# Prefetch of the output-projection operands during the last head's projection, with a new rotation of the weight slots

A Trainium2 kernel in Tile, reviewed for correctness before it was run.

## The reference

~~~python
import jax, jax.numpy as jnp
from jax import lax
import numpy as np
D_MODEL = 1024
BATCH = 1
SEQ = 1024
DEPTH = 1
N_MIXERS = 2
N_HGRN_LAYERS = (DEPTH + N_MIXERS - 1) // N_MIXERS
N_ATTN_LAYERS = (DEPTH - 1 + N_MIXERS - 1) // N_MIXERS
HGRN_HEAD_DIM = 128
HGRN_HEADS = D_MODEL // HGRN_HEAD_DIM
HGRN_CHUNK = 64
ATTN_HEADS = 16
ATTN_HEAD_DIM = D_MODEL // ATTN_HEADS
DILATED_GROUPS = ((128, 1), (512, 4), (2048, 16))
N_GROUPS = len(DILATED_GROUPS)
ATTN_BLOCK = 128
MLP_HIDDEN = 4 * D_MODEL
NORM_EPS = 1e-6
kernel_name = "hybrid_hgrn2_dilated_attn_trunk"
def _rmsnorm(x, gain):
    xf = x.astype(jnp.float32)
    y = xf * lax.rsqrt(jnp.mean(xf * xf, axis=-1, keepdims=True) + NORM_EPS)
    return (y * gain.astype(jnp.float32)).astype(x.dtype)
def _hgrn2_chunk_scan(q, k, v, log_f):
    b, s, h, dk = q.shape
    dv = v.shape[-1]
    nc = s // HGRN_CHUNK
    def to_chunks(t):
        return t.reshape(b, nc, HGRN_CHUNK, h, t.shape[-1]).transpose(1, 0, 3, 2, 4)
    causal = jnp.tril(jnp.ones((HGRN_CHUNK, HGRN_CHUNK), dtype=bool))
    def step(state, inp):
        qi, ki, vi, gi = inp
        cum = jnp.cumsum(gi, axis=2)
        o_inter = jnp.einsum('bhtk,bhkv->bhtv', qi * jnp.exp(cum), state)
        diff = cum[:, :, :, None, :] - cum[:, :, None, :, :]
        decay = jnp.exp(jnp.where(causal[:, :, None], diff, -jnp.inf))
        scores = jnp.einsum('bhtk,bhtsk,bhsk->bhts', qi, decay, ki)
        o_intra = jnp.einsum('bhts,bhsv->bhtv', scores, vi)
        last = cum[:, :, -1:, :]
        k_dec = ki * jnp.exp(last - cum)
        new_state = (jnp.exp(last[:, :, 0, :])[..., None] * state
                     + jnp.einsum('bhsk,bhsv->bhkv', k_dec, vi))
        return new_state, o_inter + o_intra
    init = jnp.zeros((b, h, dk, dv), jnp.float32)
    _, o = lax.scan(step, init, (to_chunks(q), to_chunks(k), to_chunks(v), to_chunks(log_f)))
    return o.transpose(1, 0, 3, 2, 4).reshape(b, s, h, dv)
def _hgrn2_mixer(h, w_in, lower_bound, out_norm, w_out):
    b, s, _ = h.shape
    proj = h @ w_in
    q, f, i, g = jnp.split(proj, 4, axis=-1)
    ff = f.astype(jnp.float32)
    lb = lower_bound.astype(jnp.float32)
    log_f = jnp.logaddexp(jnp.log(lb), jnp.log1p(-lb) + jax.nn.log_sigmoid(ff))
    k = (1.0 - lb) * jax.nn.sigmoid(-ff)
    qf = jax.nn.silu(q.astype(jnp.float32)) * (HGRN_HEAD_DIM ** -0.5)
    heads = lambda t: t.reshape(b, s, HGRN_HEADS, HGRN_HEAD_DIM)
    o = _hgrn2_chunk_scan(heads(qf), heads(k), heads(i.astype(jnp.float32)), heads(log_f))
    o = o * lax.rsqrt(jnp.mean(o * o, axis=-1, keepdims=True) + NORM_EPS)
    o = o.reshape(b, s, D_MODEL) * out_norm.astype(jnp.float32) * jax.nn.silu(g.astype(jnp.float32))
    return o.astype(h.dtype) @ w_out
def _banded_causal_attention(q, k, v, reach):
    n, l, h, dh = q.shape
    blk = ATTN_BLOCK
    nb = -(-l // blk)
    lp = nb * blk
    qb = jnp.pad(q, ((0, 0), (0, lp - l), (0, 0), (0, 0))).reshape(n, nb, blk, h, dh)
    pad_kv = ((0, 0), (blk, lp - l), (0, 0), (0, 0))
    kp = jnp.pad(k, pad_kv).reshape(n, nb + 1, blk, h, dh)
    vp = jnp.pad(v, pad_kv).reshape(n, nb + 1, blk, h, dh)
    kb = jnp.concatenate([kp[:, :-1], kp[:, 1:]], axis=2)
    vb = jnp.concatenate([vp[:, :-1], vp[:, 1:]], axis=2)
    bidx = jnp.arange(nb)[:, None, None]
    qpos = bidx * blk + jnp.arange(blk)[None, :, None]
    kpos = (bidx - 1) * blk + jnp.arange(2 * blk)[None, None, :]
    dist = qpos - kpos
    mask = (kpos >= 0) & (dist >= 0) & (dist <= reach)
    s = jnp.einsum('nbqhd,nbkhd->nbhqk', qb, kb).astype(jnp.float32) * (dh ** -0.5)
    s = jnp.where(mask[None, :, None], s, -jnp.inf)
    lse = jax.nn.logsumexp(s, axis=-1)
    p = jnp.exp(s - lse[..., None])
    o = jnp.einsum('nbhqk,nbkhd->nbqhd', p.astype(v.dtype), vb).astype(jnp.float32)
    o = o.reshape(n, lp, h, dh)[:, :l]
    lse = lse.transpose(0, 1, 3, 2).reshape(n, lp, h)[:, :l]
    return o, lse
def _dilated_group(q, k, v, dilation, reach):
    b, s, h, dh = q.shape
    l = s // dilation
    def split(t):
        return t.reshape(b, l, dilation, h, dh).transpose(0, 2, 1, 3, 4).reshape(b * dilation, l, h, dh)
    o, lse = _banded_causal_attention(split(q), split(k), split(v), reach)
    o = o.reshape(b, dilation, l, h, dh).transpose(0, 2, 1, 3, 4).reshape(b, s, h, dh)
    lse = lse.reshape(b, dilation, l, h).transpose(0, 2, 1, 3).reshape(b, s, h)
    return o, lse
def _dilated_attention_mixer(h, w_qkv, w_out):
    b, s, _ = h.shape
    proj = (h @ w_qkv).reshape(b, s, N_GROUPS, 3, ATTN_HEADS, ATTN_HEAD_DIM)
    outs, lses = [], []
    for g, (window, dilation) in enumerate(DILATED_GROUPS):
        o, lse = _dilated_group(proj[:, :, g, 0], proj[:, :, g, 1], proj[:, :, g, 2],
                                dilation, window // dilation)
        outs.append(o)
        lses.append(lse)
    weights = jax.nn.softmax(jnp.stack(lses, axis=0), axis=0)
    o = jnp.sum(weights[..., None] * jnp.stack(outs, axis=0), axis=0)
    return o.reshape(b, s, D_MODEL).astype(h.dtype) @ w_out
def _squared_relu_mlp(h, w1, w2):
    a = jax.nn.relu(h @ w1)
    return (a * a) @ w2
def setup_inputs(seed: int = 0) -> dict:
    key = jax.random.key(seed)
    ks = jax.random.split(key, 13)
    nrm = lambda k, shape: jax.random.normal(k, shape, jnp.float32)
    d = D_MODEL
    return {
        "x": nrm(ks[0], (BATCH, SEQ, d)),
        "norm_mix": 1.0 + 0.02 * nrm(ks[1], (DEPTH, d)),
        "norm_mlp": 1.0 + 0.02 * nrm(ks[2], (DEPTH, d)),
        "norm_final": 1.0 + 0.02 * nrm(ks[3], (d,)),
        "hgrn_w_in": nrm(ks[4], (N_HGRN_LAYERS, d, 4 * d)) * d ** -0.5,
        "hgrn_lower_bound": 0.5 * nrm(ks[5], (N_HGRN_LAYERS, d)),
        "hgrn_out_norm": 1.0 + 0.02 * nrm(ks[6], (N_HGRN_LAYERS, d)),
        "hgrn_w_out": nrm(ks[7], (N_HGRN_LAYERS, d, d)) * d ** -0.5,
        "attn_w_qkv": nrm(ks[8], (N_ATTN_LAYERS, d, N_GROUPS * 3 * d)) * d ** -0.5,
        "attn_w_out": nrm(ks[9], (N_ATTN_LAYERS, d, d)) * d ** -0.5,
        "mlp_w1": nrm(ks[10], (DEPTH, d, MLP_HIDDEN)) * d ** -0.5,
        "mlp_w2": nrm(ks[11], (DEPTH, MLP_HIDDEN, d)) * MLP_HIDDEN ** -0.5,
    }
def reference(x, norm_mix, norm_mlp, norm_final, hgrn_w_in, hgrn_lower_bound, hgrn_out_norm,
              hgrn_w_out, attn_w_qkv, attn_w_out, mlp_w1, mlp_w2):
    lb_all = jnp.cumsum(jax.nn.softmax(hgrn_lower_bound.astype(jnp.float32), axis=0), axis=0)
    lb_all = lb_all - lb_all[0]
    for layer in range(DEPTH):
        j = layer // N_MIXERS
        h = _rmsnorm(x, norm_mix[layer])
        if layer % N_MIXERS == 0:
            mix = _hgrn2_mixer(h, hgrn_w_in[j], lb_all[j], hgrn_out_norm[j], hgrn_w_out[j])
        else:
            mix = _dilated_attention_mixer(h, attn_w_qkv[j], attn_w_out[j])
        x = x + mix
        x = x + _squared_relu_mlp(_rmsnorm(x, norm_mlp[layer]), mlp_w1[layer], mlp_w2[layer])
    return _rmsnorm(x, norm_final)
_drawn_inputs = setup_inputs
def setup_inputs(seed=0):
    import zlib
    import numpy as np
    out = dict(_drawn_inputs(seed))
    spreads = {}
    factors = {'norm_mix': 3.256, 'norm_mlp': 10.342, 'norm_final': 9.034, 'hgrn_out_norm': 4.951}
    for name, (base, spread) in spreads.items():
        noise = np.random.default_rng([zlib.crc32(name.encode()), seed]).standard_normal(out[name].shape)
        drawn = base * np.exp(spread * noise) if base else spread * noise
        out[name] = __import__('jax').numpy.asarray(drawn.astype(out[name].dtype))
    for name, factor in factors.items():
        out[name] = (out[name] * factor).astype(out[name].dtype)
    return out
~~~

## The kernel before

This version passed the check below.

Parts that the change does not touch are left out, as marked.

~~~python
from contextlib import ExitStack
import concourse.bass as bass
import concourse.tile as tile
from concourse import mybir
from concourse._compat import with_exitstack
from concourse.masks import make_identity
F32 = mybir.dt.float32
F32R = mybir.dt.float32r
U8 = mybir.dt.uint8
AF = mybir.ActivationFunctionType
ALU = mybir.AluOpType
AX = mybir.AxisListType
PSUM = bass.MemoryType.PSUM
P = 128
D = 1024
T = 1024
NH = 8
NC = T // P
KB = D // P
HID = 4096
NHB = HID // P
NU = NHB // 4
EPS = 1e-6
LEVELS = (1, 2, 4, 8, 16, 32, 64)
LEAF = 32
SPACING = 1730.0
LAST_SPACING = 1800.0
AHEAD = 6
WARM = 60
@with_exitstack
def trunk(ctx: ExitStack, tc: tile.TileContext, x, gains, masks, gfin, w_in, w_out, w1, w2, out):
    nc = tc.nc
    pool = ctx.enter_context(tc.tile_pool(name="keep", bufs=1))
    dram = ctx.enter_context(tc.tile_pool(name="dram", bufs=1, space=bass.MemoryType.DRAM))
    dp = ctx.enter_context(tc.tile_pool(name="right", bufs=1, side="right"))
    psum = ctx.enter_context(tc.tile_pool(name="psum", bufs=4, space=PSUM))
    E = mybir.EngineType
# ... lines 38 to 41 left out
    ident = pool.tile([P, P], F32, name="ident")
    make_identity(nc, ident)
    gn = pool.tile([P, 4, 8], F32, name="gn")
    mk = pool.tile([P, 8, LEAF], U8, name="mk")
    neghalf = pool.tile([P, 8], F32, name="neghalf")
    nc.gpsimd.memset(neghalf, -0.5)
    def mslot(i, shape, name, dt=F32):
        return pool.tile(shape, dt, name=name, tag=f"m{i}")
    def hslot(half, kb, name):
        return pool.tile([P, 2, 512], F32R, name=name, tag=f"hT{half}{kb}")
    def dslot(i, shape, name, dt=F32):
        return dp.tile(shape, dt, name=name, tag=f"d{i}")
    hc = {}
    R = {}
    SUMS = {"t1": (0, 0), "t3": (1, 0), "t2": (1, 2), "t4": (0, 2)}
    def block_sums():
        for k in range(2):
            nc.vector.tensor_tensor(R[0, k], R[0, k], R[1, k], ALU.subtract)
        for k in range(2):
            nc.vector.tensor_tensor(R[1, k], R[1, 2 + k], R[1, k], ALU.subtract)
        for k in range(2):
            nc.vector.scalar_tensor_tensor(R[1, 2 + k], R[0, k], -1.0, R[1, 2 + k], op0=ALU.mult, op1=ALU.subtract)
        for k in range(2):
            nc.vector.scalar_tensor_tensor(R[0, 2 + k], R[1, 2 + k], -1.0, R[0, 2 + k], op0=ALU.mult, op1=ALU.subtract)
    def split_sum(n):
        half, k0 = SUMS[n]
        for kb in range(4):
            r = R[half, k0 + kb // 2][:, kb % 2]
            if n == "t4":
                t = hslot(1, kb, f"ht4{kb}")
            else:
                t = dslot(("t1", "t2", "t3").index(n) * 4 + kb, [P, 2, 512], f"h{n}{kb}", F32R)
            hc[n, kb] = t
            nc.scalar.activation(t[:, 0], r, AF.Copy)
            nc.vector.tensor_tensor(t[:, 1], r, t[:, 0].bitcast(F32), ALU.subtract)
    xs = [dslot(tb, [P, D], f"x{tb}") for tb in range(NC)]
    def load_x(tb):
        nc.sync.dma_start(xs[tb], x[tb * P:(tb + 1) * P, :])
    def rstd_of(ss, eps, width, tag):
        r = pool.tile([P, width], F32, name=f"rs_{tag}", tag=f"rs{width}", bufs=8 if width == 1 else 2)
        nc.gpsimd.tensor_scalar(r, ss, eps, None, op0=ALU.add)
        nc.gpsimd.tensor_tensor(r, r, neghalf[:, :width], ALU.pow)
        return r
    warm = psum.tile([P, 512], F32, name="warm", tag="d")
    for _ in range(WARM):
        nc.tensor.transpose(warm[:, :P], ident, ident)
    PLAIN = 2
    ORDER = (("X", "a", "B11"), ("Z", "b", "B21"), ("X", "s2", "t2"), ("Y", "s1", "t1"),
             ("X", "s3", "t3"), ("Y", "s4", "B22"), ("X", "d", "t4"))
    jobs = [(n, m) for n in range(2 * NH) for m in ("abcd" if n < PLAIN else ("a", "b", "s1", "s2", "s3", "s4", "d"))]
    index = {j: i for i, j in enumerate(jobs)}
    raws = {}
    split = {}
    def load_raw(n):
        if n < 2 * NH:
            two = [mslot(2 * (n % 2) + i, [P, 2, 512], f"raw{n}{i}") for i in range(2)]
            for i in range(2):
                nc.sync.dma_start(two[i], w_in[n, i])
            raws[n] = {"a": two[0][:, 0], "c": two[0][:, 1], "b": two[1][:, 0], "d": two[1][:, 1]}
    def add(out_, a, b):
        nc.vector.tensor_tensor(out_, a, b, ALU.add)
    def ensure(count):
        while len(split) < min(count, len(jobs)):
            i = len(split)
            n, m = jobs[i]
            r = raws[n]
            if m == "s1":
                add(r["a"], r["a"], r["c"])
                add(r["c"], r["c"], r["d"])
            if m == "s2":
                add(r["c"], r["a"], r["d"])
            if m == "s4":
                add(r["c"], r["c"], r["b"])
            src = r[{"s1": "c", "s2": "c", "s4": "c", "s3": "a"}.get(m, m)]
            w = mslot(4 + i % 8, [P, 2, 512], f"w{n}{m}", F32R)
            step = P if i < 1 else 512
            for c in range(0, 512, step):
                o = slice(c, c + step)
                nc.scalar.activation(w[:, 0, o], src[:, o], AF.Copy)
                nc.vector.tensor_tensor(w[:, 1, o], src[:, o], w[:, 0, o].bitcast(F32), ALU.subtract)
            split[i] = w
            if m == "d":
                load_raw(n + 2)
    def weight(n, m):
        i = index[n, m]
        ensure(i + 1)
        return split[i]
    def norm_stats(src, tb, scratch):
        ss = pool.tile([P, 1], F32, name=f"ss{tb}", tag="ss", bufs=8)
        nc.scalar.activation(scratch, src, AF.Square, scale=D ** -0.5, accum_out=ss)
        return rstd_of(ss, EPS, 1, f"n{tb}")
    def norm_scale(hn, src, r, on_act=False):
        if on_act:
            nc.scalar.activation(hn, src, AF.Copy, scale=r[:, 0:1])
        else:
            nc.vector.tensor_scalar(hn, src, r[:, 0:1], None, op0=ALU.mult)
    BLOCKS = (("B11", "B21"), ("B12", "B22"))
    def transposed(which, half, kb, hn):
        ps = psum.tile([P, 4, P], F32, name=f"tr{which}{half}{kb}", tag="s")
        for j in range(4):
            nc.tensor.transpose(ps[:, j, :], hn[j][:, kb * P:(kb + 1) * P], ident)
        name = BLOCKS[half][kb // 4]
        t = hc[name, kb % 4] = hslot(half, kb, f"h{which}{name}{kb}")
        return ps.rearrange("p a b -> p (a b)"), gn[:, which, kb:kb + 1], t
    hooks = []
# ... lines 147 to 158 left out
    def next_unit():
        u = units[0]
        if isinstance(u, tuple) and u not in complete:
            return False
        units.pop(0)
# ... lines 164 to 166 left out
    def pump(ns):
        owed[0] += ns
        while units and owed[0] >= spacing[0] and next_unit():
            owed[0] -= spacing[0]
        owed[0] = min(owed[0], spacing[0])
    def pass_unit(h, step):
        while h >= 0 and (h, step) not in passed:
            next_unit()
    def drain_units(left=0):
# ... lines 176 to 178 left out
    z_d = [dram.tile([P, T], F32, name=f"zd{h}") for h in range(NH - 1)]
    with tc.tile_pool(name="scan", bufs=1) as sp:
        for tb in range(4):
            load_x(tb)
        nc.scalar.dma_start(gn, gains)
        load_raw(0)
        for tb in range(4, NC):
            load_x(tb)
        load_raw(1)
        mf = sp.tile([P, 8, LEAF], F32, name="mf", tag="e", bufs=2)
        nc.scalar.dma_start(mf, masks)
        Ac = sp.tile([P, NC, LEAF], F32, name="Ac")
        lb = pool.tile([P, 8], F32, name="lb")
        lo = pool.tile([P, 8], F32, name="lbe")
        nc.vector.tensor_tensor(lb, gn[:, 3, :], gn[:, 3, :], ALU.subtract)
        nc.scalar.activation(lb, lb, AF.Exp)
        nc.vector.reciprocal(lo, lb)
        nc.vector.tensor_tensor(lo, lb, lo, ALU.mult)
        nc.vector.tensor_tensor(lb, lo, lo, ALU.subtract)
        omlb = pool.tile([P, 8], F32, name="omlb")
        nc.vector.tensor_scalar(omlb, lb, -1.0, 1.0, op0=ALU.mult, op1=ALU.add)
        qs = pool.tile([P, 8], F32, name="qs")
        nc.vector.tensor_scalar(qs, omlb, P ** -0.5, None, op0=ALU.mult)
        gz = pool.tile([P, 8], F32, name="gz")
        nc.vector.tensor_scalar(gz, gn[:, 2, :], -P ** 0.5, None, op0=ALU.mult)
        junk = sp.tile([P, D], F32, name="junk", tag="vT")
# ... lines 205 to 212 left out
        def value(half, k):
            shape, name = [P, 2, 512], f"R{half}{k}"
            if (half, k) in ((0, 0), (0, 1), (1, 0)):
                return dslot(8 + 2 * half + k, shape, name)
            tag = {(1, 1): "AT", (0, 2): "kt", (0, 3): "S", (1, 2): "oz", (1, 3): "v"}[half, k]
            return sp.tile(shape, F32, name=name, tag=tag)
        def transposes_1(half):
            def one(kb):
                flat, g, t = transposed(0, half, kb, xs[4 * half:4 * half + 4])
                nc.scalar.activation(t[:, 0], flat, AF.Copy, scale=g)
                nc.vector.scalar_tensor_tensor(t[:, 1], flat, g, t[:, 0].bitcast(F32), op0=ALU.mult, op1=ALU.subtract)
                if kb % 2 == 0:
                    R[half, kb // 2] = value(half, kb // 2)
# ... lines 226 to 230 left out
        for _ in range(3):
            hook()
        hooks += [lambda tb=tb: stats_1(tb) for tb in range(4, NC)]
        hooks += [lambda tb=tb: norm_scale(xs[tb], xs[tb], rs[tb]) for tb in range(4, NC)]
        hooks += [lambda: None] * 3 + transposes_1(1)
        def halves(a, m):
            return a.rearrange("p (n two m) -> p n two m", two=2, m=m)
        def carry_q(q, f, m):
            n = T // (2 * m)
# ... lines 240 to 253 left out
        def tiles(h, tl, *names):
            for n in names:
                if n not in tl:
                    pass_unit(h - shapes[n][1], "all" if n == "q" else n)
                    tl[n] = sp.tile(shapes[n][0], F32, name=f"{n}{h}", tag=n, bufs=shapes[n][1])
        def part(h, name):
            return sp.tile([P, 512], F32, name=f"{name}{h}", tag="e", bufs=2)
        HALF = [slice(0, 512), slice(512, 1024)]
        def q_part(h, tl, first, src):
            tiles(h, tl, "q", "qd")
            qd = tl["qd"][:, first // LEAF:(first + src.shape[1]) // LEAF, :LEAF]
            pv = src.rearrange("p (n l) -> p n l", l=LEAF)
            nc.scalar.activation(qd, pv, AF.Sigmoid)
            nc.vector.scalar_tensor_tensor(qd, qd, qs[:, h:h + 1], pv, op0=ALU.mult, op1=ALU.mult)
        def f_half(h, tl, half, src, sign):
            tiles(h, tl, "k", "f")
            f, k = tl["f"][:, HALF[half]], tl["k"][:, HALF[half]]
            nc.scalar.activation(f, src, AF.Sigmoid, scale=sign)
            nc.scalar.activation(k, src, AF.Sigmoid, scale=-sign)
        def f_bound(h, f):
            nc.vector.tensor_scalar(f, f, omlb[:, h:h + 1], lb[:, h:h + 1], op0=ALU.mult, op1=ALU.add)
        def g_half(h, tl, half, src, sign):
            tiles(h, tl, "sg")
            sig = part(h, f"sig{half}")
            sg = tl["sg"][:, HALF[half]]
            nc.scalar.activation(sig, src, AF.Sigmoid, scale=sign)
            if sign > 0:
                nc.vector.scalar_tensor_tensor(sg, src, -1.0, sig, op0=ALU.mult, op1=ALU.mult)
            else:
                nc.vector.tensor_tensor(sg, sig, src, ALU.mult)
        def plain_pair(h, tl, j, half):
            for r in range(2):
                p_ = psum.tile([P, 512], F32, name=f"pp{h}{j}{half}{r}", tag="d")
                for k in range(2):
                    w = weight(2 * h + j, "abcd"[2 * r + k])
                    for kb in range(4):
# ... lines 290 to 293 left out
                        if kb == 2 or (j, half, r, k) == (0, 0, 0, 0):
                            i = index[2 * h + j, "abcd"[2 * r + k]]
                            ensure(min(i + 3, 4 * PLAIN) if half == 0 else i + 4)
                        pump(650.0)
                if (j, r) == (0, 0):
                    q_part(h, tl, 512 * half, p_)
                elif j == 0:
                    f_half(h, tl, half, p_, 1.0)
                    f_bound(h, tl["f"][:, HALF[half]])
                elif r == 0:
                    tiles(h, tl, "vT")
                    nc.scalar.activation(tl["vT"][:, HALF[half]], p_, AF.Copy)
                else:
                    g_half(h, tl, half, p_, 1.0)
        def pair(h, tl, j):
            n = 2 * h + j
            bank = {}
            for i, (b, m, src) in enumerate(ORDER):
                first = b not in bank
                if first:
                    bank[b] = psum.tile([P, 512], F32, name=f"p{b}{n}", tag="d")
                p_ = bank[b]
                w = weight(n, m)
                for kb in range(4):
                    c = slice(kb * P, (kb + 1) * P)
                    t = hc[src, kb]
                    split_mm(p_, w[:, 0, c], w[:, 1, c], t[:, 0], t[:, 1], first and kb == 0, kb == 3,
                             skip_group_check=True)
                    if kb == 1:
                        ensure(index[n, m] + AHEAD)
                    pump(650.0)
                if m in ("a", "s2", "s4", "b"):
                    name = "q" if j == 0 else "vT"
                    tiles(h, tl, name)
                    half = int(m in ("s2", "s4"))
                    dst = tl[name][:, HALF[half]]
                    if m in ("a", "s2"):
                        nc.scalar.activation(dst, p_, AF.Copy)
                    else:
                        add(dst, dst, p_)
                        if j == 0 and half:
                            q_part(h, tl, 0, tl["q"])
                elif m == "s1":
                    e = part(h, f"e{j}")
                    nc.scalar.activation(e, p_, AF.Copy)
                elif m == "s3":
                    add(e, e, p_)
                    (f_half, g_half)[j](h, tl, 1, e, -1.0)
                else:
                    (f_half, g_half)[j](h, tl, 0, p_, -1.0)
                    if j == 0:
                        f_bound(h, tl["f"])
        def prefixes(tl):
            q, f, qd = tl["q"], tl["f"], tl["qd"]
            qb = q.rearrange("p (n l) -> p n l", l=LEAF)
            nc.vector.tensor_tensor(qb, qd[:, :, :LEAF], f.rearrange("p (n l) -> p n l", l=LEAF), ALU.mult)
            nc.scalar.activation(qd[:, :, 32:48], qb[:, :, 1::2], AF.Copy)
            carry_q(q, f, 1)
            q4 = q.rearrange("p (n b j) -> p n b j", b=8, j=4)
            f4 = f.rearrange("p (n b j) -> p n b j", b=8, j=4)
            x1 = qd[:, :, 48:64].rearrange("p n (b j) -> p n b j", j=2)
            x0 = qd[:, :, 64:80].rearrange("p n (b j) -> p n b j", j=2)
            nc.scalar.activation(x1, q4[:, :, :, 2:4], AF.Copy)
            nc.vector.tensor_tensor(x0, q4[:, :, :, 2:4], f4[:, :, :, 1:2].to_broadcast([P, 32, 8, 2]), ALU.mult)
        def scan_units(h, tl):
            q, k, f = tl["q"], tl["k"], tl["f"]
            st = {}
            def free(*names):
                passed.update((h, n) for n in names)
            def small():
                pss = []
                for g in range(2):
                    ps = psum.tile([P, 4, 80], F32, name=f"lv{h}_0_{g}", tag="s")
                    pss.append(ps)
# ... lines 368 to 386 left out
            def prefixes_2():
                qe = st["qe"] = sp.tile([P, T // LEAF, 80], F32, name=f"qe{h}", tag="qd", bufs=1)
                q8 = q.rearrange("p (n b j) -> p n b j", b=4, j=8)
                nc.scalar.activation(qe[:, :, :16].rearrange("p n (b j) -> p n b j", j=4), q8[:, :, :, 4:8], AF.Copy)
                carry_q(q, f, 4)
                q16, f16 = (a.rearrange("p (n b j) -> p n b j", b=2, j=16) for a in (q, f))
                x1, x0 = (qe[:, :, c:c + 16].rearrange("p n (b j) -> p n b j", j=8) for c in (16, 32))
                nc.scalar.activation(x1, q16[:, :, :, 8:16], AF.Copy)
                nc.vector.tensor_tensor(x0, q16[:, :, :, 8:16], f16[:, :, :, 7:8].to_broadcast([P, 32, 2, 8]), ALU.mult)
            def middle():
                ps = psum.tile([P, NC, 48], F32, name=f"lv{h}_4", tag="s")
# ... lines 398 to 403 left out
                carry(8)
                for i, j, lo in ((4, 4, 0), (5, 8, 16), (6, 8, 32)):
                    odd = [a.rearrange("p c (b two j) -> p c b two j", two=2, j=j)[:, :, :, 1, :]
                           for a in (Ac, mk[:, i:i + 1, :])]
                    pv = ps[:, :, lo:lo + 16].rearrange("p c (b j) -> p c b j", j=j)
                    nc.vector.copy_predicated(odd[0], odd[1].to_broadcast([P, NC, 16 // j, j]), pv)
                free("qd")
            def leaf(m, i):
                def run():
                    ps = psum.tile([P, NC, LEAF], F32, name=f"lv{h}_{m}", tag="s")
                    for c in range(NC):
                        for b in range(P // LEAF):
                            s = slice(c * P + b * LEAF, c * P + (b + 1) * LEAF)
                            nc.tensor.matmul(ps[b * LEAF:(b + 1) * LEAF, c, :], k[:, s], q[:, s],
                                             start=True, stop=True)
                    carry(m)
                    nc.vector.copy_predicated(Ac, mk[:, i:i + 1, :].to_broadcast([P, NC, LEAF]), ps)
                    if m == LEAF // 2:
                        for b in range(P // LEAF):
                            r = slice(b * LEAF, (b + 1) * LEAF)
                            nc.scalar.activation(AT[r, :, r], Ac[r, :, :], AF.Copy)
                return run
            def carry(m):
                carry_q(q, f, m)
                carry_k(k, f, m)
                if m == 64:
                    tot = st["tot"] = sp.tile([P, NC], F32, name=f"tot{h}", tag="tot", bufs=2)
                    fv = halves(f, m)
                    nc.vector.tensor_tensor(tot, fv[:, :, 0, m - 1], fv[:, :, 1, m - 1], ALU.mult)
                else:
                    carry_f(f, m)
            def big(m):
                def run():
                    ps = psum.tile([P, NC // 2, m], F32, name=f"lv{h}_{m}", tag="s")
                    for c in range(NC):
                        for s0 in range(0, P, 2 * m):
                            s = slice(c * P + s0, c * P + s0 + m)
# ... lines 441 to 443 left out
                    for s0 in range(0, P, 2 * m):
                        for par in range(2):
                            nc.scalar.activation(AT[s0:s0 + m, par::2, s0 + m:s0 + 2 * m],
                                                 ps[s0 + m * par:s0 + m * (par + 1)], AF.Copy)
                    carry(m)
                return run
            def kt():
                t = st["kt"] = sp.tile([P, NC - 1, P], F32, name=f"kt{h}", tag="kt")
                for g in range(2):
                    ps = psum.tile([P, 4, P], F32, name=f"kt{h}{g}", tag="s")
                    for j in range(4):
                        c = 4 * g + j
                        if c < NC - 1:
                            nc.tensor.transpose(ps[:, j, :], k[:, c * P:(c + 1) * P], ident)
                    n = 4 - g
                    nc.scalar.activation(t[:, 4 * g:4 * g + n, :], ps[:, :n, :], AF.Copy)
                free("k", "f")
            def vt():
                v = st["v"] = sp.tile([P, NC, P], F32, name=f"v{h}", tag="v")
                for g in range(2):
                    ps = psum.tile([P, 4, P], F32, name=f"vt{h}{g}", tag="s")
                    for j in range(4):
                        c = 4 * g + j
                        nc.tensor.transpose(ps[:, j, :], tl["vT"][:, c * P:(c + 1) * P], ident)
                    nc.scalar.activation(v[:, 4 * g:4 * g + 4, :], ps, AF.Copy)
                free("vT")
            def kv():
                S = st["S"] = sp.tile([P, NC - 1, P], F32, name=f"S{h}", tag="S")
                v = st["v"]
                for g in range(2):
                    ps = psum.tile([P, 4, P], F32, name=f"kv{h}{g}", tag="s")
# ... lines 475 to 478 left out
                    for j in range(n):
                        c = 4 * g + j
                        if c == 0:
                            nc.vector.tensor_copy(S[:, 0, :], ps[:, 0, :])
                        else:
                            nc.vector.scalar_tensor_tensor(S[:, c, :], S[:, c - 1, :], st["tot"][:, c:c + 1],
                                                           ps[:, j, :], op0=ALU.mult, op1=ALU.add)
            def o_unit():
                v = st["v"]
                z = st["z"] = sp.tile([P, NC, P], F32, name=f"z{h}", tag="oz")
                ss = sp.tile([P, NC], F32, name=f"zs{h}", tag="zs", bufs=2)
                st["o"] = []
                for g in range(2):
                    ps = psum.tile([P, 4, P], F32, name=f"o{h}{g}", tag="s")
# ... lines 493 to 499 left out
                    for j in range(4):
                        c = 4 * g + j
                        nc.scalar.activation(z[:, c, :], ps[:, j, :], AF.Square, accum_out=ss[:, c:c + 1])
                st["r"] = rstd_of(ss, P * EPS, NC, f"z{h}")
                free("all")
            def z_unit():
                for c in range(NC):
                    nc.scalar.activation(st["z"][:, c, :], st["o"][c // 4][:, c % 4, :], AF.Copy,
                                         scale=st["r"][:, c:c + 1])
            def zt():
                z = tl["sg"]
                for a in range(2):
                    ps = psum.tile([P, 4, P], F32, name=f"zt{h}{a}", tag="s")
                    for j in range(4):
                        nc.tensor.transpose(ps[:, j, :], st["z"][:, 4 * a + j, :], ident)
                    o = HALF[a]
                    nc.vector.scalar_tensor_tensor(z[:, o], ps.rearrange("p a b -> p (a b)"), gz[:, h:h + 1], z[:, o],
                                                   op0=ALU.mult, op1=ALU.mult)
                    if h < NH - 1:
                        nc.sync.dma_start(z_d[h][:, o], z[:, o])
                free("sg")
            return ([None] * (6 if h == 0 else 3) + [small, None, None] + [middle, None, leaf(16, 7)]
                    + [big(32), big(64), None, kt, ("values", h), vt, kv, None, o_unit, z_unit, None, zt])
        heads = {0: {}}
        tl = heads[0]
        plain_pair(0, tl, 0, 0)
        plain_pair(0, tl, 1, 0)
        while hooks:
            hook()
        in_order.close()
        block_sums()
        for n in ("t1", "t3", "t2"):
            split_sum(n)
        AT = sp.tile([P, NC, P], F32, name="AT", tag="AT")
        nc.gpsimd.memset(AT, 0.0)
        plain_pair(0, tl, 0, 1)
        prefixes(tl)
        units.extend(scan_units(0, tl))
        plain_pair(0, tl, 1, 1)
        split_sum("t4")
        complete.add(("values", 0))
        for h in range(1, NH):
            tl = heads[h] = {}
            pair(h, tl, 0)
            prefixes(tl)
            units.extend(scan_units(h, tl))
            if h == NH - 1:
                spacing[0] = LAST_SPACING
            pair(h, tl, 1)
            complete.add(("values", h))
        zh, wo = {}, {}
        items = [("z", half, h) for half in (0,) for h in range(NH - 1)] + [("w", 0, h) for h in range(NH)]
        items += [("z", 1, h) for h in range(NH - 1)] + [("w", 1, h) for h in range(NH)]
        item_no = [0]
        def place(what, half, h):
            if what == "z":
                return hslot(half, (h, (h + 4) % 8)[half], f"zh{half}{h}")
            return dslot((h, (8, 9, 10, 11, 0, 1, 2, 3)[h])[half], [P, 2, 512], f"wo{half}{h}", F32R)
        def split_value(t, src):
            nc.scalar.activation(t[:, 0], src, AF.Copy)
            nc.vector.tensor_tensor(t[:, 1], src, t[:, 0].bitcast(F32), ALU.subtract)
        def fetch(what, half, lo, hi):
            for h0 in range(lo, hi, 2):
                raw = mslot(item_no[0] % 4, [P, 2, 512], f"i{what}{half}{h0}")
                item_no[0] += 1
                for i in range(min(2, hi - h0)):
                    h = h0 + i
                    src = z_d[h][:, HALF[half]] if what == "z" else w_out[h * P:(h + 1) * P, HALF[half]]
                    nc.sync.dma_start(raw[:, i], src)
                for i in range(min(2, hi - h0)):
                    h = h0 + i
                    t = (zh if what == "z" else wo)[half, h] = place(what, half, h)
                    split_value(t, raw[:, i])
        xs = [mslot(4 + tb, [P, D], f"xr{tb}") for tb in range(NC)]
        def proj_out(tbs, dh, hs, after=None):
            o = HALF[dh]
            for tb in tbs:
                c = slice(tb % 4 * P, (tb % 4 + 1) * P)
                p_ = psum.tile([P, 512], F32, name=f"op{dh}{tb}{hs[0]}", tag="d")
                for i, h in enumerate(hs):
                    z, w = zh[tb // 4, h], wo[dh, h]
                    split_mm(p_, z[:, 0, c], z[:, 1, c], w[:, 0, o0], w[:, 1, o0], i == 0, i == len(hs) - 1)
                    pump(650.0)
                add(xs[tb][:, o], xs[tb][:, o], p_)
                if after:
                    after(tb)
        o0 = slice(0, 512)
        A, B = range(NC // 2), range(NC // 2, NC)
        last = NH - 1
        fetch("z", 0, 0, last)
        fetch("w", 0, 0, last)
        for tb in range(NC):
            load_x(tb)
        proj_out(A, 0, range(last))
        fetch("z", 1, 0, last)
        fetch("w", 0, last, NH)
        proj_out(B, 0, range(last))
        fetch("w", 1, 0, 4)
        drain_units()
        for half in range(2):
            t = zh[half, last] = place("z", half, last)
            split_value(t, heads[last]["sg"][:, HALF[half]])
        proj_out(A, 0, (last,))
        proj_out(B, 0, (last,))
        fetch("w", 1, 4, NH)
    SEQ = (("X", "a", "B11"), ("Y", "s1", "t1"), ("X", "s2", "t2"), ("Y", "s4", "B22"),
           ("X", "s3", "t3"), ("Z", "b", "B21"), ("X", "d", "t4"))
    NS = len(SEQ)
    BANK = {"X": "d", "Y": "s", "Z": "s"}
    cp = ctx.enter_context(tc.tile_pool(name="mlp", bufs=1, reuse_waits="tile"))
    x1 = [dram.tile([P, D], F32, name=f"xd{tb}") for tb in range(NC)]
    act_d = {(n, u): dram.tile([P, 2, 512], F32, name=f"ad{n}{u}") for _, _, n in SEQ for u in range(NU)}
    def slot(k, shape, name, dt=F32):
        return cp.tile(shape, dt, name=name, tag=f"c{k}")
    raw_no = [0]
    raw = {}
    def raw_tile(name):
        k = raw_no[0] % 9
        raw_no[0] += 1
        if k < 2:
            return mslot(k, [P, D], name)
        return slot((12, 13, 14, 8, 9, 10, 11)[k - 2], [P, D], name)
    def load_w1(u, blocks):
        for m in blocks:
            t = raw[m, u] = raw_tile(f"u{m}{u}")
            nc.sync.dma_start(t, w1[u, "abcd".index(m)])
    w_no = [0]
    def split_w(src, name):
        k = 2 + 2 * (w_no[0] % 5)
        w_no[0] += 1
        hi, lo = mslot(k, [P, D], f"{name}h", F32R), mslot(k + 1, [P, D], f"{name}l", F32R)
        nc.scalar.activation(hi, src, AF.Copy)
        nc.vector.tensor_tensor(lo, src, hi.bitcast(F32), ALU.subtract)
        return hi, lo
    def first_sums(r, u, s3):
        s = r["s3", u] = s3
        add(s, r["a", u], r["c", u])
        add(r["c", u], r["c", u], r["d", u])
    def block_sum(r, m, u):
        if m in ("s2", "s4"):
            add(r["c", u], r["c", u], r[{"s2": "a", "s4": "b"}[m], u])
        return r["c" if m in ("s1", "s2", "s4") else m, u]
    load_w1(0, "abcd")
    hm = [slot(tb, [P, D], f"hm{tb}") for tb in range(4)]
# ... lines 644 to 646 left out
    def transposes_2(half, hn):
        def one(kb):
# ... lines 649 to 651 left out
            r = R[half, kb // 2][:, kb % 2]
            nc.scalar.activation(r, flat, AF.Copy, scale=g)
            if kb % 2:
                nc.scalar.activation(t[:, 0], r, AF.Copy)
            else:
                nc.vector.tensor_copy(t[:, 0], r)
            nc.vector.tensor_tensor(t[:, 1], r, t[:, 0].bitcast(F32), ALU.subtract)
        return [lambda kb=kb: one(kb) for kb in range(KB)]
    def norm_first(tb):
        nc.sync.dma_start(x1[tb], xs[tb])
        rs[tb] = norm_stats(xs[tb], 8 + tb, hm[tb])
        if tb in (1, 2):
            norm_scale(hm[tb - 1], xs[tb - 1], rs[tb - 1], True)
        if tb == 3:
            norm_scale(hm[2], xs[2], rs[2])
            w0["a"] = split_w(raw["a", 0], "wa0")
            norm_scale(hm[3], xs[3], rs[3])
            w0["b"] = split_w(raw["b", 0], "wb0")
    def norm_second(tb):
        nc.sync.dma_start(x1[tb], xs[tb])
        rs[tb] = norm_stats(xs[tb], 8 + tb, junk)
        for _ in range((0, 2, 3, 3)[tb - 4]):
            hook()
    order_all(E.SP)
    proj_out(A, 1, range(NH), norm_first)
    hooks += transposes_2(0, hm)
    proj_out(B, 1, range(NH), norm_second)
    while hooks:
        hook()
# ... lines 681 to 683 left out
    def act_tile(n, u):
        return slot({"e11": u % 2, "e22": 2, "e12": 3, "e21": 4 if u else 13, "t1": 5, "t2": 6, "t4": 7}[n], [P, 2, 512], f"{n}{u}")
    def square(t):
        nc.scalar.activation(t, t, AF.Square)
# ... lines 688 to 690 left out
    def store(n, u, t):
        nc.sync.dma_start(act_d[n, u], t)
    def combos_1(u, e):
        t1 = e["t1"] = act_tile("t1", u)
        nc.vector.tensor_tensor(t1, e["e11"], e["e12"], ALU.subtract)
        store("t1", u, t1)
        nc.vector.tensor_tensor(e["e12"], e["e22"], e["e12"], ALU.subtract)
        store("t3", u, e["e12"])
        t2 = e["t2"] = act_tile("t2", u)
        nc.vector.scalar_tensor_tensor(t2, t1, -1.0, e["e22"], op0=ALU.mult, op1=ALU.subtract)
        store("t2", u, t2)
    def combos_2(u, e):
        t4 = act_tile("t4", u)
        nc.vector.scalar_tensor_tensor(t4, e["t2"], -1.0, e["e21"], op0=ALU.mult, op1=ALU.subtract)
        store("t4", u, t4)
    def plain_mm(i, half):
        pss = [psum.tile([P, 512], F32, name=f"pl{i}{half}{p}", tag="d") for p in range(2)]
# ... lines 708 to 723 left out
    hooks += transposes_2(1, hn)
    w0["c"] = split_w(raw["c", 0], "wc0")
    hooks.insert(4, lambda: w0.update(d=split_w(raw["d", 0], "wd0")))
    c11 = plain_mm(0, 0)
    while hooks:
# ... lines 729 to 742 left out
    LOOK = 2
    ws, sides, raw2 = {}, {}, {}
    acts_in = {}
    def load_act(k):
        if k < len(steps) and steps[k][0] == 2:
            u, n = steps[k][1], steps[k][5]
            t = acts_in[k] = slot((8, 9, 13)[k % 3], [P, 2, 512], f"ai{k}")
            nc.sync.dma_start(t, act_d[n, u])
    def load_w2(m, u):
        v = u % 4
        tag = {"a": f"hT0{v}", "c": f"hT1{4 + v}", "d": f"hT0{4 + v}", "b": f"hT1{v}"}[m]
        t = raw2[m, u] = pool.tile([P, D], F32, name=f"v{m}{u}", tag=tag)
        nc.sync.dma_start(t, w2[u, "abcd".index(m)])
    def prep(k):
        if k >= len(steps) or k in ws:
            return
        which, u, v, _, m, n = steps[k]
        if which == 1:
            if m == "s1":
                first_sums(raw, u, raw_tile(f"us3{u}"))
            ws[k] = split_w(block_sum(raw, m, u), f"w{m}{u}")
            return
        x = acts_in.pop(k)
        j = (k - first_2) % 5
        if j == 2:
            hi, lo = (mslot(i, [P, 2, 512], f"a{i}{k}", F32R) for i in range(2))
        else:
            pair = ((14, 12), (10, 11), None, (0, 1), (2, 3))[j]
            hi, lo = (slot(c, [P, 2, 512], f"a{i}{k}", F32R) for i, c in enumerate(pair))
        nc.scalar.activation(hi, x, AF.Copy)
        nc.vector.tensor_tensor(lo, x, hi.bitcast(F32), ALU.subtract)
# ... lines 774 to 810 left out
    GOES = {"a": (0, 0, ALU.add), "s1": (1, 1, ALU.subtract), "s2": (1, 0, ALU.add), "s4": (1, 0, ALU.add),
            "s3": (1, 1, ALU.subtract), "b": (0, 0, ALU.add), "d": (0, 1, ALU.subtract)}
    def load_acc(tb):
        t = acc[tb] = dp.tile([P, D], F32, name=f"acc{tb}", tag=f"d{tb}")
        nc.sync.dma_start(t, x1[tb])
    def fs(name):
        return pool.tile([P, 1], F32, name=name, tag="fs", bufs=12)
    def out_tile(tb):
        return dp.tile([P, D], F32, name=f"ot{tb}", tag=f"d{9 + tb % 3}")
# ... lines 820 to 855 left out
    for k, (which, u, v, s, m, n) in enumerate(steps):
        first = m in ("a", "s1", "b")
        ending = which == 2 and u >= 4
        if first and v == 0:
            banks[s] = [psum.tile([P, 512], F32, name=f"m{which}{s}{u}{p}", tag=BANK[s]) for p in range(2 * which)]
# ... lines 861 to 880 left out
        if (u, m) == (4, "a"):
            gf = dp.tile([P, D], F32, name="gf", tag="d8")
# ... lines 883 to 914 left out
def kernel(**inputs):
# ... lines 916 to 941 left out
    args = [nc.dram_tensor(f"in_{k}", a.shape, mybir.dt.from_np(a.dtype), kind="ExternalInput").ap()
            for k, a in arrays.items()]
    args.append(nc.dram_tensor("out", (T, D), F32, kind="ExternalOutput").ap())
# ... lines 945 to 949 left out
~~~

## The change

The output projection should not wait at the end of the scan phase for its operands. The loads and hi/lo splits of `z` (half 0) and `w_out` (half 0) for heads 0 to 6 are therefore issued from inside the last `pair(7, 1)`, after its steps `b`, `s2`, `s1` and `s3`. `PLACES` permutes the eight weight slots so that the last weights leave `m8` to `m11` free early as staging, while `m4` to `m7` free up in the order in which the `x` reload takes them. Staging slots are now named explicitly at each `fetch` call, and `load_x` moves ahead of the definition of `proj_out`.

~~~diff
--- before.py
+++ after.py
@@ -89,8 +89,9 @@
     ORDER = (("X", "a", "B11"), ("Z", "b", "B21"), ("X", "s2", "t2"), ("Y", "s1", "t1"),
              ("X", "s3", "t3"), ("Y", "s4", "B22"), ("X", "d", "t4"))
     jobs = [(n, m) for n in range(2 * NH) for m in ("abcd" if n < PLAIN else ("a", "b", "s1", "s2", "s3", "s4", "d"))]
     index = {j: i for i, j in enumerate(jobs)}
+    PLACES = (6, 7, 8, 9, 10, 4, 11, 5)
     raws = {}
     split = {}
     def load_raw(n):
         if n < 2 * NH:
@@ -112,9 +113,9 @@
                 add(r["c"], r["a"], r["d"])
             if m == "s4":
                 add(r["c"], r["c"], r["b"])
             src = r[{"s1": "c", "s2": "c", "s4": "c", "s3": "a"}.get(m, m)]
-            w = mslot(4 + i % 8, [P, 2, 512], f"w{n}{m}", F32R)
+            w = mslot(PLACES[i % 8], [P, 2, 512], f"w{n}{m}", F32R)
             step = P if i < 1 else 512
             for c in range(0, 512, step):
                 o = slice(c, c + step)
                 nc.scalar.activation(w[:, 0, o], src[:, o], AF.Copy)
@@ -342,8 +343,10 @@
                 else:
                     (f_half, g_half)[j](h, tl, 0, p_, -1.0)
                     if j == 0:
                         f_bound(h, tl["f"])
+                if (h, j) == (last, 1) and m in LEFT:
+                    fetch(*LEFT[m])
         def prefixes(tl):
             q, f, qd = tl["q"], tl["f"], tl["qd"]
             qb = q.rearrange("p (n l) -> p n l", l=LEAF)
             nc.vector.tensor_tensor(qb, qd[:, :, :LEAF], f.rearrange("p (n l) -> p n l", l=LEAF), ALU.mult)
@@ -519,8 +522,29 @@
                         nc.sync.dma_start(z_d[h][:, o], z[:, o])
                 free("sg")
             return ([None] * (6 if h == 0 else 3) + [small, None, None] + [middle, None, leaf(16, 7)]
                     + [big(32), big(64), None, kt, ("values", h), vt, kv, None, o_unit, z_unit, None, zt])
+        zh, wo = {}, {}
+        last = NH - 1
+        def place(what, half, h):
+            if what == "z":
+                return hslot(half, (h, (h + 4) % 8)[half], f"zh{half}{h}")
+            return dslot((h, (8, 9, 10, 11, 0, 1, 2, 3)[h])[half], [P, 2, 512], f"wo{half}{h}", F32R)
+        def split_value(t, src):
+            nc.scalar.activation(t[:, 0], src, AF.Copy)
+            nc.vector.tensor_tensor(t[:, 1], src, t[:, 0].bitcast(F32), ALU.subtract)
+        def fetch(what, half, heads_, places):
+            for h0, m in zip(heads_[::2], places):
+                raw = mslot(m, [P, 2, 512], f"i{what}{half}{h0}")
+                two = range(h0, min(h0 + 2, heads_[-1] + 1))
+                for h in two:
+                    src = z_d[h][:, HALF[half]] if what == "z" else w_out[h * P:(h + 1) * P, HALF[half]]
+                    nc.sync.dma_start(raw[:, h - h0], src)
+                for h in two:
+                    t = (zh if what == "z" else wo)[half, h] = place(what, half, h)
+                    split_value(t, raw[:, h - h0])
+        LEFT = {"b": ("z", 0, range(last - 1), (0, 1, 8)), "s2": ("w", 0, range(4), (10, 11)),
+                "s1": ("w", 0, range(4, last), (0, 1)), "s3": ("z", 0, range(last - 1, last), (9,))}
         heads = {0: {}}
         tl = heads[0]
         plain_pair(0, tl, 0, 0)
         plain_pair(0, tl, 1, 0)
@@ -546,32 +570,11 @@
             if h == NH - 1:
                 spacing[0] = LAST_SPACING
             pair(h, tl, 1)
             complete.add(("values", h))
-        zh, wo = {}, {}
-        items = [("z", half, h) for half in (0,) for h in range(NH - 1)] + [("w", 0, h) for h in range(NH)]
-        items += [("z", 1, h) for h in range(NH - 1)] + [("w", 1, h) for h in range(NH)]
-        item_no = [0]
-        def place(what, half, h):
-            if what == "z":
-                return hslot(half, (h, (h + 4) % 8)[half], f"zh{half}{h}")
-            return dslot((h, (8, 9, 10, 11, 0, 1, 2, 3)[h])[half], [P, 2, 512], f"wo{half}{h}", F32R)
-        def split_value(t, src):
-            nc.scalar.activation(t[:, 0], src, AF.Copy)
-            nc.vector.tensor_tensor(t[:, 1], src, t[:, 0].bitcast(F32), ALU.subtract)
-        def fetch(what, half, lo, hi):
-            for h0 in range(lo, hi, 2):
-                raw = mslot(item_no[0] % 4, [P, 2, 512], f"i{what}{half}{h0}")
-                item_no[0] += 1
-                for i in range(min(2, hi - h0)):
-                    h = h0 + i
-                    src = z_d[h][:, HALF[half]] if what == "z" else w_out[h * P:(h + 1) * P, HALF[half]]
-                    nc.sync.dma_start(raw[:, i], src)
-                for i in range(min(2, hi - h0)):
-                    h = h0 + i
-                    t = (zh if what == "z" else wo)[half, h] = place(what, half, h)
-                    split_value(t, raw[:, i])
         xs = [mslot(4 + tb, [P, D], f"xr{tb}") for tb in range(NC)]
+        for tb in range(NC):
+            load_x(tb)
         def proj_out(tbs, dh, hs, after=None):
             o = HALF[dh]
             for tb in tbs:
                 c = slice(tb % 4 * P, (tb % 4 + 1) * P)
@@ -584,25 +587,20 @@
                 if after:
                     after(tb)
         o0 = slice(0, 512)
         A, B = range(NC // 2), range(NC // 2, NC)
-        last = NH - 1
-        fetch("z", 0, 0, last)
-        fetch("w", 0, 0, last)
-        for tb in range(NC):
-            load_x(tb)
         proj_out(A, 0, range(last))
-        fetch("z", 1, 0, last)
-        fetch("w", 0, last, NH)
+        fetch("z", 1, range(last), (2, 3, 0, 1))
+        fetch("w", 0, range(last, NH), (2,))
         proj_out(B, 0, range(last))
-        fetch("w", 1, 0, 4)
+        fetch("w", 1, range(4), (3, 0))
         drain_units()
         for half in range(2):
             t = zh[half, last] = place("z", half, last)
             split_value(t, heads[last]["sg"][:, HALF[half]])
         proj_out(A, 0, (last,))
         proj_out(B, 0, (last,))
-        fetch("w", 1, 4, NH)
+        fetch("w", 1, range(4, NH), (1, 2))
     SEQ = (("X", "a", "B11"), ("Y", "s1", "t1"), ("X", "s2", "t2"), ("Y", "s4", "B22"),
            ("X", "s3", "t3"), ("Z", "b", "B21"), ("X", "d", "t4"))
     NS = len(SEQ)
     BANK = {"X": "d", "Y": "s", "Z": "s"}
~~~

## The check

The check is the build for the chip, then a run in the instruction-level simulator with its race detector on. The run must end, and the outputs must be finite and agree with the reference within bounds. The ways it can end:

A. it passes
B. a data race: two accesses to the same memory (SBUF, PSUM or DRAM) that nothing orders, a PSUM bank conflict among them
C. a semaphore race: a wait that different increments can meet, or an increment or clear that is not ordered with a wait and can change what the wait sees
D. deadlock or hang: instructions wait on each other for ever, whether the build finds the cycle, the simulator stops, or the run times out
E. NaN or inf turns up in an output or on the way
F. wrong values: finite, but they differ from the reference by more than the check allows
G. a read of memory that was never written or still holds another tile's data, or an access out of bounds
H. the build refuses the kernel: no space, an operand or instruction that the hardware rules do not allow, or a check of the builder such as low-precision accumulation
I. the chip stops the program with an error

## The review, before the run

**Weight slots.** `PLACES = (6, 7, 8, 9, 10, 4, 11, 5)` has eight distinct entries. Job i therefore still displaces job i-8, and only the names change. Jobs 0 to 7 are plain, and pair n starts at 8 + 7(n-2).
- Job 98 (n=14, `d`) has 98 % 8 = 2, so it sits in m8.
- Jobs 99 to 105 (`a b s1 s2 s3 s4 d` of n=15) sit in m9, m10, m4, m11, m5, m6, m7.
- At step `b`, `ensure(100 + 6)` has already written all 106 splits, so no later weight can claim a slot that `fetch` takes.

**Staging.**
- `"b"` uses m0, m1 and m8. The first two held raw 14, last read by job 98; m8 held that job's weight, used in `pair(7, 0)`.
- `"s2"` uses m10 (weight `b`) and m11 (weight `s2`), both spent.
- `"s1"` reuses m0 and m1 after the z splits.
- `"s3"` uses m9 (weight `a`).
- After the pair, m2 and m3 held raw 15, which is fully split.
- `xr0` to `xr7` follow in m4 to m11. The later m0 to m3 uses each come after a split that reads the previous tile.

**Destinations for z.** z half 0, heads 0 to 5, goes to hT00 to hT05, which are B11 (step `a`) and B21 (step `b`). `ORDER` reads neither again. Head 6 goes to hT06. z half 1 goes to B22 and `t4`, and is still written after the pair.

**Destinations for w_out.** This is the doubtful place. `"s2": ("w", 0, range(4), (10, 11))` places w 0 to 3 in d0 to d3, which are `t1`. `t1` is read by the next step, `("Y", "s1", "t1")`, so the code writes the new tile before the old one's last reads. These are separate tiles. `t1` is released only after all its accessors, the later matmuls included, so `wo00` to `wo03` wait for s1.

A cycle would need s1 to depend on those splits.
- Its weight (job 101) is already split.
- Its bank is one of four tagged `d`, and `pair(7, 0)` has evacuated its own three.
- Its `t1` is already there.

Even with ACT strictly in order, the s1 matmuls come first and unblock it. w 4 to 6 go to d4 to d6 (`t2`), spent at `s2`.

**z_d written before read.** A read placed before `zt` in the code would see unwritten DRAM, so the unit counts matter. A head has 21 units, head 0 has 24. Before head 0's units exist, `owed` fills to its cap of 1730. From there to the end of `pair(7, 0)` there are 16 + 13·28 = 380 pumps.
- (1730 + 380·650) / 1730 gives 143 units, remainder 1340.
- Head 6's `zt` is the 150th unit.
- At spacing 1800, steps a, b, s2, s1 and s3 run 2, 1, 2, 1 and 1 units, so by this count, with no unit forced, `zt` lands inside s3, before that step's `fetch`.
- Any unit forced by `pass_unit` only moves it earlier. `g_half` at s3 also calls `tiles(h, tl, "sg")`, which forces head 6's `zt` if `sg` has one buffer; that count is in the lines left out.

Heads 0 to 5 finished long before step `b`. The DRAM tiles carry the write-to-read dependency, so the load waits for the store's completion.

**Indices.** `range(4, 7)[::2]` is 4, 6, and `min(h0 + 2, heads_[-1] + 1)` trims the odd tail. `range(6, 7)` and `range(7, 8)` give one head each. The half-filled raw tile is read only in its written half. All seven z heads and all eight w heads are fetched for both halves. `last`, `LEFT` and `fetch` are bound before the first `pair` call. Tile names stay unique.

**Head 7.** `place("z", half, last)` gives hT07 and hT13, and `wo[0, 7]` gives d7. None is taken earlier. `fetch("w", 1, range(4, NH), (1, 2))` reuses d0 to d3 after `proj_out(B, 0, range(last))`.

**PSUM and numerics.** Accumulation groups, flags and bank tags are unchanged. The same splits and products are summed in the same order. No slot is added, so space does not grow.

**Least trust:** the early `wo00` to `wo03` tiles over `t1`, then the position of head 6's `zt`.

Chances: A 0.87, B 0.01, C 0.01, D 0.05, E 0.01, F 0.01, G 0.02, H 0.02, I 0.00.

Forecast: A

## The result

The version passed the check.

## An earlier try

An earlier version of this change produced NaN or inf:

~~~text
NonfiniteError: zd6_154 has 65536 nan elements, 100%
~~~

From that version to this one:

~~~diff
--- before.py
+++ after.py
@@ -536,20 +536,20 @@
             for h0, m in zip(heads_[::2], places):
                 raw = mslot(m, [P, 2, 512], f"i{what}{half}{h0}")
                 two = range(h0, min(h0 + 2, heads_[-1] + 1))
                 for h in two:
                     src = z_d[h][:, HALF[half]] if what == "z" else w_out[h * P:(h + 1) * P, HALF[half]]
                     nc.sync.dma_start(raw[:, h - h0], src)
                 for h in two:
                     t = (zh if what == "z" else wo)[half, h] = place(what, half, h)
                     split_value(t, raw[:, h - h0])
-        LEFT = {"b": ("z", 0, range(last), (0, 1, 8, 9)), "s2": ("w", 0, range(4), (10, 11)),
-                "s1": ("w", 0, range(4, last), (0, 1))}
+        LEFT = {"b": ("z", 0, range(last - 1), (0, 1, 8)), "s2": ("w", 0, range(4), (10, 11)),
+                "s1": ("w", 0, range(4, last), (0, 1)), "s3": ("z", 0, range(last - 1, last), (9,))}
         heads = {0: {}}
         tl = heads[0]
         plain_pair(0, tl, 0, 0)
         plain_pair(0, tl, 1, 0)
         while hooks:
             hook()
         in_order.close()
         block_sums()
         for n in ("t1", "t3", "t2"):
~~~

## Why

The place that decides the result is the read of `z_d[6]`. `z_d[h]` is written only by `nc.sync.dma_start(z_d[h][:, o], z[:, o])` in `zt`, which runs as a unit popped by `pump` or forced by `pass_unit`. The tracked dependencies put a load behind a store only if the store has already been traced when the load is traced. A load traced first counts as an earlier read, and the store is then ordered after it.

The earlier try shows the slip. It fetched z for `range(last)`, heads 0 to 6, after step `b` of `pair(7, 1)`, and failed with `zd6_154 has 65536 nan elements, 100%`. That is 128 x 512, exactly one half of `z_d[6]`, all of it unwritten. The only printed difference is `LEFT`: head 6 moves to `"s3"` and the other entries stay. So head 6's `zt` had not been traced at the fetch after `b`, and it had been at the fetch after `s3`.

The counts agree, taking `spacing[0]` to start at `SPACING`, each `next_unit` call to issue one unit (those lines are left out), and no unit to be forced by `pass_unit`, which would only move the later ones earlier.
- Head 0 has 24 units and each later head 21, so head 6's `zt` is number 150.
- 380 pumps of 650 from a full 1730 give 143 units by the end of `pair(7, 0)`, with 1340 left over.
- At `LAST_SPACING` the steps `a`, `b`, `s2`, `s1`, `s3` add 2, 1, 2, 1, 1.
- After `b` the total is 146, four short. After `s1` it is 149, one short. The second pump of `s3` issues number 150.

By this count, which takes no unit to be forced, a fetch of head 6 after `s1` would still be too early (not run); a forced unit could bring `zt` ahead of it. A second guard may exist: at `s3`, `g_half` calls `tiles(h, tl, "sg")`, which forces head 6's `zt` if `sg` has one buffer. That buffer count is left out, so the runs do not settle which mechanism holds the order. Heads 0 to 5 end at unit 129, well before `b`.

The next risk is `"s2": ("w", 0, range(4), (10, 11))`. In code order the waiter, the first writes of `wo00` to `wo03` into d0 to d3, stands before the last reads by the holder, the `s1` matmuls on `t1`. The `wo` tiles wait for those matmuls, and no edge runs back:
- the weight of `s1`, job 101, was already split in `pair(7, 0)`, at the latest by the `ensure(96 + 6)` of its step `s3`;
- its bank is the third that this pair takes of four tagged `d`;
- by the count, the one unit in the pumps of `s1` is number 149, a `None`. `z_unit`, number 148, is traced before the fetch. No PE work of a unit therefore sits among the `s1` matmuls waiting on ACT work behind the splits.

The weight slots hold because `PLACES` is a permutation, so job i still displaces job i-8. Of the last eight weights, m8 belongs to job 98 and was spent in `pair(7, 0)`; m9, m10 and m11 are spent at `a`, `b` and `s2`. Each is staged only afterwards. m0 and m1 held raw 14, and nothing refills them, because `load_raw(16)` does nothing.

The destinations are spent as well. Heads 0 to 6 of z half 0 land on B11 and B21, which `ORDER` does not read after `b`. The `w` tiles 4 to 6 land on `t2`, read last at `s2`.

The numbers hold because the same splits and products enter the sums in the same order. No run shows how much room the unit count leaves beyond these two placements.

## On a chip

The simulator fills unwritten memory with NaN, which is what exposed the early read; what such DRAM holds on a chip is not shown here. The Trainium skill page "DMA: Bandwidth & Descriptors" says a DMA that reads what an earlier one wrote must wait on its completion semaphore, and that sharing a queue does not order them. The load of `z_d[6]`, traced soon after its store, rests on that wait, and no chip run is shown.

## The review in hindsight

The forecast was right. The step that decided it was the unit count: "Head 6's `zt` is the 150th unit", landing "inside s3, before that step's `fetch`". The earlier try agrees with it, since the same count gives 146 after `b`, where the read came back unwritten. The review also found the possible second guard through `tiles(h, tl, "sg")` and said that its buffer count is in lines left out.

One step was thinner than it sounded: "Even with ACT strictly in order, the s1 matmuls come first and unblock it." The `s1` matmuls share PE with whatever units its pumps issue. Had one of those units held PE work needing ACT results traced after the `wo` splits, strict order on ACT would have closed a cycle. The review's own counts make that unit number 149, a `None`, with `z_unit` before the fetch, so the claim stands. The review did not look at which unit it was.

## What to carry to other kernels

When a load is hoisted ahead of its old place, find the traced position of the store it depends on; dependency tracking cannot order a read behind a write that the code has not yet issued. If the store is issued by a pacing counter, count the units to the hoisted read, as a read traced before the store gets unwritten or older data. Here the same read gave an all-NaN tile after step `b` and passed after `s3`. An NaN count that equals one slice of a buffer is a hint of which load read it.
